# Final down-projection: each contraction tile split into two 64-row halves that run as paired row tiles on the tensor engine

A Trainium2 kernel in raw Bass, reviewed for correctness before it was run.

## The reference

~~~python
import math
import jax, jax.numpy as jnp
from jax import lax
import numpy as np
D_MODEL = 1024
BATCH = 1
SEQ = 256
DEPTH = 2
N_MIXERS = 2
MIX_WIDTH = 2 * D_MODEL
EPS = 1e-6
MEM_LEN = 256
MEM_HEADS = 4
MEM_WIDTH = MIX_WIDTH // 4
MEM_HEAD_DIM = MEM_WIDTH // MEM_HEADS
SSD_HEAD_DIM = 64
SSD_INNER = MIX_WIDTH - MEM_WIDTH
SSD_HEADS = SSD_INNER // SSD_HEAD_DIM
SSD_GROUPS = 4
SSD_HEADS_PER_GROUP = SSD_HEADS // SSD_GROUPS
SSD_STATE = 128
SSD_CONV = 4
SSD_CHUNK = 128
SSD_CONV_DIM = SSD_INNER + 2 * SSD_GROUPS * SSD_STATE
SSD_IN = SSD_INNER + SSD_CONV_DIM + SSD_HEADS + MEM_WIDTH
SB_HEAD_DIM = 128
SB_WIDTH = MIX_WIDTH - MEM_WIDTH
SB_HEADS = SB_WIDTH // SB_HEAD_DIM
SB_BLOCK = 128
SB_IN = 3 * SB_WIDTH + MEM_WIDTH
FFN_HIDDEN = ((-(-8 * D_MODEL // 3) + 255) // 256) * 256
N_SSD_LAYERS = (DEPTH + 1) // 2
N_SB_LAYERS = DEPTH // 2
kernel_name = "hybrid_ssd_stickbreak_memxattn_trunk"
def _rmsnorm(x, g):
    xf = x.astype(jnp.float32)
    y = xf * lax.rsqrt(jnp.mean(xf * xf, axis=-1, keepdims=True) + EPS)
    return (y * g.astype(jnp.float32)).astype(x.dtype)
def _swiglu(h, w_gate_up, w_down):
    g, u = jnp.split(h @ w_gate_up, 2, axis=-1)
    return (jax.nn.silu(g) * u) @ w_down
def _memory_attention(q, mem_n, w_kv, q_g, k_g):
    b, s = q.shape[:2]
    m = mem_n.shape[1]
    q = _rmsnorm(q.reshape(b, s, MEM_HEADS, MEM_HEAD_DIM), q_g)
    k, v = jnp.split(mem_n @ w_kv, 2, axis=-1)
    k = _rmsnorm(k.reshape(b, m, MEM_HEADS, MEM_HEAD_DIM), k_g)
    v = v.reshape(b, m, MEM_HEADS, MEM_HEAD_DIM)
    scores = jnp.einsum("bshd,bmhd->bhsm", q, k).astype(jnp.float32) * (MEM_HEAD_DIM ** -0.5)
    p = jax.nn.softmax(scores, axis=-1).astype(v.dtype)
    o = jnp.einsum("bhsm,bmhd->bshd", p, v)
    return o.reshape(b, s, MEM_WIDTH)
def _causal_depthwise_conv(u, w, bias):
    c = u.shape[-1]
    out = lax.conv_general_dilated(
        u, w[:, None, :].astype(u.dtype), window_strides=(1,),
        padding=[(SSD_CONV - 1, 0)], dimension_numbers=("NWC", "WIO", "NWC"),
        feature_group_count=c)
    return out + bias
def _ssd_chunked(xs, dt, a, bm, cm):
    b, s = xs.shape[:2]
    nc = s // SSD_CHUNK
    L, G, R, P, N = SSD_CHUNK, SSD_GROUPS, SSD_HEADS_PER_GROUP, SSD_HEAD_DIM, SSD_STATE
    f32 = jnp.float32
    xdt = (xs.astype(f32) * dt[..., None]).reshape(b, nc, L, G, R, P)
    da = (dt * a).reshape(b, nc, L, G, R)
    bm = bm.astype(f32).reshape(b, nc, L, G, N)
    cm = cm.astype(f32).reshape(b, nc, L, G, N)
    cs = jnp.cumsum(da, axis=2)
    causal = jnp.tril(jnp.ones((L, L), dtype=bool))[:, :, None, None]
    seg = jnp.where(causal, cs[:, :, :, None] - cs[:, :, None, :], -jnp.inf)
    w_intra = jnp.einsum("bclgn,bcsgn->bclsg", cm, bm)[..., None] * jnp.exp(seg)
    y_diag = jnp.einsum("bclsgr,bcsgrp->bclgrp", w_intra, xdt)
    decay_to_end = jnp.exp(cs[:, :, -1:] - cs)
    chunk_states = jnp.einsum("bclgn,bclgr,bclgrp->bcgrpn", bm, decay_to_end, xdt)
    chunk_decay = jnp.exp(cs[:, :, -1])
    def step(state, inp):
        st, dec = inp
        return state * dec[..., None, None] + st, state
    h0 = jnp.zeros((b, G, R, P, N), f32)
    _, h_in = lax.scan(step, h0, (jnp.moveaxis(chunk_states, 1, 0), jnp.moveaxis(chunk_decay, 1, 0)))
    h_in = jnp.moveaxis(h_in, 0, 1)
    y_off = jnp.einsum("bclgn,bcgrpn->bclgrp", cm, h_in) * jnp.exp(cs)[..., None]
    return (y_diag + y_off).reshape(b, s, SSD_HEADS, P)
def _ssd_mix(h, mem_n, w_in, conv_w, conv_b, dt_bias, a_log, d_skip, norm_g, w_out,
             mem_w_kv, mq_g, mk_g):
    b, s, _ = h.shape
    proj = h @ w_in
    z, xbc, dt_raw, q_mem = jnp.split(
        proj, [SSD_INNER, SSD_INNER + SSD_CONV_DIM, SSD_INNER + SSD_CONV_DIM + SSD_HEADS], axis=-1)
    xbc = jax.nn.silu(_causal_depthwise_conv(xbc, conv_w, conv_b))
    xs, bm, cm = jnp.split(xbc, [SSD_INNER, SSD_INNER + SSD_GROUPS * SSD_STATE], axis=-1)
    dt = jax.nn.softplus(dt_raw.astype(jnp.float32) + dt_bias.astype(jnp.float32))
    a = -jnp.exp(a_log.astype(jnp.float32))
    xs = xs.reshape(b, s, SSD_HEADS, SSD_HEAD_DIM)
    y = _ssd_chunked(xs, dt, a,
                     bm.reshape(b, s, SSD_GROUPS, SSD_STATE),
                     cm.reshape(b, s, SSD_GROUPS, SSD_STATE))
    y = y + d_skip.astype(jnp.float32)[:, None] * xs.astype(jnp.float32)
    y = y.reshape(b, s, SSD_INNER) * jax.nn.silu(z.astype(jnp.float32))
    gs = SSD_INNER // SSD_GROUPS
    y = _rmsnorm(y.reshape(b, s, SSD_GROUPS, gs), norm_g.reshape(SSD_GROUPS, gs))
    y = y.reshape(b, s, SSD_INNER).astype(h.dtype)
    o_mem = _memory_attention(q_mem, mem_n, mem_w_kv, mq_g, mk_g)
    return jnp.concatenate([y, o_mem], axis=-1) @ w_out
def _stick_breaking(q, k, v):
    seq = q.shape[1]
    scale = SB_HEAD_DIM ** -0.5
    outs = []
    for blk in range(seq // SB_BLOCK):
        t0 = blk * SB_BLOCK
        end = t0 + SB_BLOCK
        qb, kb, vb = q[:, t0:end], k[:, :end], v[:, :end]
        z = jnp.einsum("bthd,bshd->bhts", qb, kb).astype(jnp.float32) * scale
        causal = jnp.arange(end)[None, :] < jnp.arange(t0, end)[:, None]
        log_1m = jnp.where(causal, jax.nn.log_sigmoid(-z), 0.0)
        log_survive = lax.cumsum(log_1m, axis=3, reverse=True) - log_1m
        w = jnp.where(causal, jnp.exp(jax.nn.log_sigmoid(z) + log_survive), 0.0)
        outs.append(jnp.einsum("bhts,bshd->bthd", w.astype(vb.dtype), vb))
    return jnp.concatenate(outs, axis=1)
def _sb_mix(h, mem_n, w_in, q_g, k_g, w_out, mem_w_kv, mq_g, mk_g):
    b, s, _ = h.shape
    q, k, v, q_mem = jnp.split(h @ w_in, [SB_WIDTH, 2 * SB_WIDTH, 3 * SB_WIDTH], axis=-1)
    shp = (b, s, SB_HEADS, SB_HEAD_DIM)
    q = _rmsnorm(q.reshape(shp), q_g)
    k = _rmsnorm(k.reshape(shp), k_g)
    o = _stick_breaking(q, k, v.reshape(shp)).reshape(b, s, SB_WIDTH)
    o_mem = _memory_attention(q_mem, mem_n, mem_w_kv, mq_g, mk_g)
    return jnp.concatenate([o, o_mem], axis=-1) @ w_out
def setup_inputs(seed: int = 0) -> dict:
    key = jax.random.key(seed)
    ks = jax.random.split(key, 24)
    nrm = jax.random.normal
    res_scale = 1.0 / math.sqrt(2 * DEPTH)
    dt = jnp.exp(jax.random.uniform(ks[10], (N_SSD_LAYERS, SSD_HEADS))
                 * (math.log(0.1) - math.log(0.001)) + math.log(0.001))
    return {
        "x": nrm(ks[0], (BATCH, SEQ, D_MODEL), jnp.float32),
        "mem": nrm(ks[1], (BATCH, MEM_LEN, D_MODEL), jnp.float32),
        "mix_norm_g": 1.0 + 0.02 * nrm(ks[2], (DEPTH, D_MODEL)),
        "ffn_norm_g": 1.0 + 0.02 * nrm(ks[3], (DEPTH, D_MODEL)),
        "mem_norm_g": 1.0 + 0.02 * nrm(ks[4], (D_MODEL,)),
        "mem_w_kv": nrm(ks[5], (DEPTH, D_MODEL, 2 * MEM_WIDTH)) * D_MODEL ** -0.5,
        "mem_q_norm_g": 1.0 + 0.02 * nrm(ks[6], (DEPTH, MEM_HEAD_DIM)),
        "mem_k_norm_g": 1.0 + 0.02 * nrm(ks[7], (DEPTH, MEM_HEAD_DIM)),
        "ssd_w_in": nrm(ks[8], (N_SSD_LAYERS, D_MODEL, SSD_IN)) * D_MODEL ** -0.5,
        "ssd_conv_w": nrm(ks[9], (N_SSD_LAYERS, SSD_CONV, SSD_CONV_DIM)) * SSD_CONV ** -0.5,
        "ssd_conv_b": 0.02 * nrm(ks[11], (N_SSD_LAYERS, SSD_CONV_DIM)),
        "ssd_dt_bias": dt + jnp.log(-jnp.expm1(-dt)),
        "ssd_a_log": jnp.log(jax.random.uniform(ks[12], (N_SSD_LAYERS, SSD_HEADS), minval=1.0, maxval=16.0)),
        "ssd_d": 1.0 + 0.02 * nrm(ks[13], (N_SSD_LAYERS, SSD_HEADS)),
        "ssd_norm_g": 1.0 + 0.02 * nrm(ks[14], (N_SSD_LAYERS, SSD_INNER)),
        "ssd_w_out": nrm(ks[15], (N_SSD_LAYERS, MIX_WIDTH, D_MODEL)) * MIX_WIDTH ** -0.5 * res_scale,
        "sb_w_in": nrm(ks[16], (N_SB_LAYERS, D_MODEL, SB_IN)) * D_MODEL ** -0.5,
        "sb_q_norm_g": 1.0 + 0.02 * nrm(ks[17], (N_SB_LAYERS, SB_HEAD_DIM)),
        "sb_k_norm_g": 1.0 + 0.02 * nrm(ks[18], (N_SB_LAYERS, SB_HEAD_DIM)),
        "sb_w_out": nrm(ks[19], (N_SB_LAYERS, MIX_WIDTH, D_MODEL)) * MIX_WIDTH ** -0.5 * res_scale,
        "ffn_w_gate_up": nrm(ks[20], (DEPTH, D_MODEL, 2 * FFN_HIDDEN)) * D_MODEL ** -0.5,
        "ffn_w_down": nrm(ks[21], (DEPTH, FFN_HIDDEN, D_MODEL)) * FFN_HIDDEN ** -0.5 * res_scale,
    }
def reference(x, mem, mix_norm_g, ffn_norm_g, mem_norm_g, mem_w_kv, mem_q_norm_g, mem_k_norm_g,
              ssd_w_in, ssd_conv_w, ssd_conv_b, ssd_dt_bias, ssd_a_log, ssd_d, ssd_norm_g, ssd_w_out,
              sb_w_in, sb_q_norm_g, sb_k_norm_g, sb_w_out, ffn_w_gate_up, ffn_w_down):
    mem_n = _rmsnorm(mem, mem_norm_g)
    for i in range(DEPTH):
        j = i // N_MIXERS
        h = _rmsnorm(x, mix_norm_g[i])
        if i % N_MIXERS == 0:
            mix = _ssd_mix(h, mem_n, ssd_w_in[j], ssd_conv_w[j], ssd_conv_b[j], ssd_dt_bias[j],
                           ssd_a_log[j], ssd_d[j], ssd_norm_g[j], ssd_w_out[j],
                           mem_w_kv[i], mem_q_norm_g[i], mem_k_norm_g[i])
        else:
            mix = _sb_mix(h, mem_n, sb_w_in[j], sb_q_norm_g[j], sb_k_norm_g[j], sb_w_out[j],
                          mem_w_kv[i], mem_q_norm_g[i], mem_k_norm_g[i])
        x = x + mix
        x = x + _swiglu(_rmsnorm(x, ffn_norm_g[i]), ffn_w_gate_up[i], ffn_w_down[i])
    return x
_drawn_inputs = setup_inputs
def setup_inputs(seed=0):
    import zlib
    import numpy as np
    out = dict(_drawn_inputs(seed))
    spreads = {}
    factors = {'mix_norm_g': 3.895,
     'ffn_norm_g': 5.524,
     'mem_norm_g': 8.0,
     'mem_q_norm_g': 8.0,
     'mem_k_norm_g': 8.0,
     'ssd_conv_b': 4.892,
     'ssd_d': 180.96,
     'ssd_norm_g': 6.254,
     'sb_q_norm_g': 93.487,
     'sb_k_norm_g': 35.147}
    for name, (base, spread) in spreads.items():
        noise = np.random.default_rng([zlib.crc32(name.encode()), seed]).standard_normal(out[name].shape)
        drawn = base * np.exp(spread * noise) if base else spread * noise
        out[name] = __import__('jax').numpy.asarray(drawn.astype(out[name].dtype))
    for name, factor in factors.items():
        out[name] = (out[name] * factor).astype(out[name].dtype)
    return out
~~~

## The kernel before

This version passed the check below.

Parts that the change does not touch are left out, as marked.

~~~python
from contextlib import ExitStack
import concourse.bass as bass
from concourse import mybir
P = 128
SEQ, D, MEM = 256, 1024, 256
TOK = SEQ // P
KT = D // P
MIX = 2 * D
MEM_W = MIX // 4
MEM_HEADS = 4
INNER = MIX - MEM_W
GROUPS, STATE, HP = 4, 128, 64
HEADS = INNER // HP
HPG = HEADS // GROUPS
GW = INNER // GROUPS
CONV = 4
CONV_DIM = INNER + 2 * GROUPS * STATE
SB_HEADS = INNER // P
FFN = ((-(-8 * D // 3) + 255) // 256) * 256
EPS = 1e-6
FT = CONV_DIM // P
MT = MIX // P
HT = FFN // P
SCALE = float(P) ** -0.5
RING = 4
COLS = 512
UNIT_KT = 4
QM0 = INNER + CONV_DIM
DTQ = (HEADS + MEM_W) // 2
XB = INNER
# ... lines 31 to 38 left out
FFN_BLOCKS = FFN // 256
FFN_PAIRS = (FFN_BLOCKS + 1) // 2
OUT0_ROWS = [12, 0, 14, 2, 4, 6, 8, 10]
OUT1_ROWS = [12, 14, 0, 2, 4, 6, 8, 10]
DOWN_ROWS = list(range(0, HT, 2))
# ... lines 44 to 51 left out
UNITS = U_DOWN1 + len(DOWN_ROWS)
U_SEG = 17
# ... lines 54 to 61 left out
GC = [(g, c) for g in range(GROUPS) for c in range(TOK)]
HEAD_NORMS = ["qm0", "km0", "km1", "qm1", "k0", "k1", "k2", "q0", "q1", "q2"]
PLAN = {u: [] for u in range(-1, UNITS)}
# ... lines 65 to 159 left out
NO_BANK = ("ksq", "kq", "kg", "gate", "silu", "seg", "segm", "pn", "dt", "memsq", "memnorm", "sps", "zd", "hn", "hr", "hm", "tq", "ts")
EARLY, MIDDLE = ("seg", "pn", "zd", "sps", "hn"), ("segm",)
USES = {s: i for i, s in enumerate(s for u in sorted(PLAN) for s in PLAN[u] if s[0] not in NO_BANK)}
NAT = {"B": ("xb", 0, 1), "qm0": ("hT", "qm0", 1), "C": ("xb", 1, 1), "xs0": ("xb", 2, 1),
       "xs1": ("xb", 3, 1), "xs2": ("xb", 4, 1), "km0": ("hT", "km0", 1), "km1": None}
NAT.update({n: ("hT", n, 1) for n in ("qm1", "k0", "k1", "k2", "q0", "q1", "q2")})
NAT_ORDER = list(NAT)
assert HEAD_NORMS == [n for n in NAT_ORDER if n[0] in "kq"]
CONV_TILES = [12, 16, 0, 4, 8]
def trunk(nc, x, mem, mix_norm_g, ffn_norm_g, mem_norm_g, mem_w_kv, mem_q_norm_g, mem_k_norm_g,
# ... lines 170 to 172 left out
    ACT, ALU, AX = mybir.ActivationFunctionType, mybir.AluOpType, mybir.AxisListType
    ctx = ExitStack()
    with ctx:
        def sb(name, shape, dt=F):
            return ctx.enter_context(nc.sbuf_tensor(name, shape, dt))
        def under(specs):
            guards = [nc.sbuf_tensor(*s) for s in specs]
# ... lines 180 to 183 left out
        UW = UNIT_KT * COLS
# ... lines 185 to 200 left out
        ROWS_A, ROWS_B = 80 + 20 + 8, 16 + 12 + 6
# ... lines 202 to 251 left out
        acc = [[ctx.enter_context(nc.psum_tensor(f"acc{i}{j}", [P, COLS], F)) for j in range(2)]
               for i in range(2)]
        bank = [ctx.enter_context(nc.psum_tensor(f"bank{i}", [P, COLS], F)) for i in range(4)]
        cs_rows = nc.dram_tensor("cs_rows", (TOK * GROUPS, HPG * P), F, kind="Internal").ap()
        sems = {}
        def S(name):
            if name not in sems:
                sems[name] = ctx.enter_context(nc.semaphore(name))
# ... lines 260 to 273 left out
        SRC = []
# ... lines 275 to 284 left out
        LANDED = []
        for u, (src, _) in enumerate(SRC):
            LANDED.append((LANDED[u - RING] if u >= RING else 0) + 16 * (2 if isinstance(src, list) else 1))
        FIRST = [(0, 1), (1, 2), (2, 4)]
        PIECES = [u if u < 2 else 1 for u in range(UNITS)]
        PIECES[1] = 2
        def split_count(u, piece):
            return sum(PIECES[:u]) + piece + 1
        def piece_cols(u, piece):
            n = SRC[u][1] // PIECES[u]
            return slice(piece * n, (piece + 1) * n)
        def wait_landed(eng, u, piece):
            if piece == 0:
                eng.wait_ge(raw_landed[u % RING], LANDED[u])
            else:
                eng.wait_ge(S(f"raw_rest{u}"), 16)
        ENDS = {}
# ... lines 302 to 311 left out
        for u in sorted(ENDS):
            kind, a = ENDS[u][:2]
            done_before[a] = total
            total += 3 if kind == "rows" else 1
        def wait_acc(eng, u, j, rows_j=None):
            kind, a = ENDS[u][:2]
            if j == (3 if kind == "rows" else 1):
                eng.wait_ge(unit_used, u + 1)
            else:
                eng.wait_ge(acc_done, done_before[a] + j + 1)
        ROWS_AT = [A_OUT0, A_DOWN0, A_OUT1, A_DOWN1]
        MODE = {}
# ... lines 324 to 344 left out
        BLOCK_ACC = {n: A_IN0 + i for i, (n, _, _) in enumerate(IN0)}
# ... lines 346 to 350 left out
        def whole(ap, k):
            return ap.unsqueeze(1).broadcast_to([P, k, ap.shape[1]])
        def heads_of(c, g, n=HPG, first=0):
            at = c * HEADS + g * HPG + first
            return slice(at, at + n)
# ... lines 356 to 359 left out
        MIX_G = ROWS_A + ROWS_B
        XT_GAIN = [MIX_G, ROWS_A, MIX_G + KT, ROWS_A + KT, 100]
        NORM_G = ROWS_A + 16
        MQ, MK, SQ_, SK_ = ROWS_A + 28, ROWS_A + 30, ROWS_A + 32, ROWS_A + 33
# ... lines 364 to 378 left out
        SC_ORDER = [(l, hp, t) for l in range(2) for hp in range(2) for t in range(TOK)]
        block = ctx.enter_context(nc.Block())
        @block.sync
        def _(sp):
# ... lines 383 to 417 left out
            for u in range(2, UNITS):
# ... lines 419 to 422 left out
                if u >= RING:
                    sp.wait_ge(unit_used, u - RING + 1)
                srcs = src if isinstance(src, list) else [src]
                dst = raw[u % RING][:, 0:n].rearrange("p (t g n) -> p t g n", t=srcs[0].shape[1], g=len(srcs))
                for g, part in enumerate(srcs):
                    sp.dma_start(dst[:, :, g, :], part).then_inc(raw_landed[u % RING], 16)
                if u == 8 + RING:
                    cs_out()
# ... lines 431 to 525 left out
        def _(act):
# ... lines 527 to 536 left out
            def split_piece(v, piece):
                c = piece_cols(v, piece)
                wait_landed(act, v, piece)
                f(hi[v % RING][:, c], raw[v % RING][:, c]).then_inc(hi_ready, 1)
            def split_to(u):
                while split_at[0] < min(u, UNITS):
# ... lines 543 to 564 left out
            def end_block(u, a, name, width):
# ... lines 566 to 570 left out
                if name == "qm1":
                    act.wait_ge(S("rstd"), 4)
                if name in NAT_ORDER and NAT_ORDER.index(name) >= 2:
                    user = NAT[NAT_ORDER[NAT_ORDER.index(name) - 2]]
                    if user:
# ... lines 576 to 578 left out
                for t in range(TOK):
                    wait_acc(act, u, t)
                    ps, r = acc[a % 2][t], rs[:, t:t + 1]
                    if name == "dtq0":
                        link(f(dtv[:, t * HEADS:(t + 1) * HEADS], ps[:, 0:HEADS], scale=r))
# ... lines 584 to 586 left out
                    elif name[0] == "z":
                        j = int(name[1])
                        last = f(zs[:, t, j * COLS:(j + 1) * COLS], ps[:], ACT.Silu if j else ACT.Copy, scale=r)
                    elif name[:2] == "vm":
                        last = f(vm[int(name[2])][:, t, :], ps[:], scale=r)
                    elif name[0] == "v":
                        j = int(name[1])
                        last = f(vn[:, t, j * COLS:(j + 1) * COLS], ps[:], scale=r)
                    else:
                        last = f(natb(name)[:, t, :], ps[:], scale=r)
                    last.then_inc(acc_free[a % 2], 1)
                name = "qm0" if name == "dtq1" else name
                if name in HEAD_NORMS and name != "km1":
                    wait_acc_read(act, a, 1)
                    wait_acc_read(act, a - 1, 1)
# ... lines 602 to 633 left out
            def conv_silu(i, h):
                wait_read(act, ("xb", i, h))
                if i >= 3 and h == 0:
                    wait_full(act, ("xsn", i - 3, 1))
                dst = bcT[:, 4 * i + 2 * h:4 * i + 2 * h + 2, :] if i < 2 else xsT[:, 2 * h:2 * h + 2, :]
                f(dst, conv[h][:], ACT.Silu).then_inc(S("conv_silu"), 1)
            def steps(step):
# ... lines 641 to 680 left out
                elif kind == "xsn":
                    _, j, t = step
                    wait_full(act, step)
                    read(step, f(y[:, t, j * COLS:(j + 1) * COLS], T(step)[:]))
                elif kind == "Bn":
                    wait_full(act, step)
# ... lines 687 to 698 left out
                elif kind == "gate":
                    half = step[1]
                    if half == 0:
                        wait_acc_read(act, BLOCK_ACC["z0"], 1)
                        for t in range(TOK):
                            f(zs[:, t, 0:COLS], zs[:, t, 0:COLS], ACT.Silu).then_inc(S("z_silu"), 1)
                    for g in (2 * half, 2 * half + 1):
                        act.wait_ge(S("gated"), g + 1)
# ... lines 707 to 718 left out
                elif kind == "sc":
                    _, l, hp, t = step
                    i = SC_ORDER.index((l, hp, t))
                    if l == 1 and hp == t == 0:
                        act.preload_act_table_set("natural_log_exp_and_others")
                    act.wait_ge(S("score_max"), i + 1)
# ... lines 725 to 776 left out
            for u in range(-1, UNITS):
                if u == -1 or u in ENDS and ENDS[u][0] == "rows":
                    if u == UNITS - 1:
                        break
                    if u == -1:
                        first_inputs()
                    else:
                        for t in range(TOK):
                            split_to(u + 2 + t)
                            for step in PLAN[u]:
                                if step[0] == "xT" and step[2] == t:
                                    steps(step)
                        split_to(u + 4)
# ... lines 790 to 792 left out
                    if u in (U_FFN0 - 1, U_FFN1 - 1):
                        act.preload_act_table_set("silu_and_others")
                    continue
                for step in PLAN[u]:
                    if step[0] in EARLY:
# ... lines 798 to 802 left out
                if u in ENDS:
# ... lines 804 to 806 left out
                    elif kind == "ffn":
# ... lines 808 to 810 left out
                        for t in range(TOK):
                            wait_acc(act, u, t)
                            f(sg[:, j % 2, t, :], acc[a % 2][t][:, 0:256], ACT.Silu,
                              scale=rstd_x[2 * l + 1][:, t:t + 1]).then_inc(S("gate_silu"), 1)
                for step in PLAN[u]:
                    if step[0] not in EARLY + MIDDLE:
                        steps(step)
            for t in range(TOK):
                for h in range(2):
                    act.wait_ge(S("x_added"), 13 + 2 * t + h)
                    c = slice(h * COLS, (h + 1) * COLS)
                    act.dma_start(out[0, t * P:(t + 1) * P, c], xr[:, t, c]).then_inc(S("out_written"), 16)
            act.wait_ge(S("out_written"), 64)
        @block.vector
        def _(dve):
# ... lines 826 to 832 left out
            def split_piece(w, piece):
                c = piece_cols(w, piece)
                dve.wait_ge(hi_ready, split_count(w, piece))
                v.tensor_tensor(lo[w % RING][:, c], raw[w % RING][:, c],
                                hi[w % RING][:, c].bitcast(F), ALU.subtract).then_inc(lo_ready, 1)
            def split_to(u):
                while split_at[0] < min(u, UNITS):
# ... lines 840 to 842 left out
            def rsqrt(dst, ssq, n, count, done, nth):
                a, h, t = v8[:, 0:n], h8[:, 0:n], t8[:, 0:n]
                link(v.tensor_scalar(a, ssq, 1.0 / count, EPS, ALU.mult, ALU.add))
                link(v.tensor_scalar(t.bitcast(I32), a.bitcast(I32), 1, None, ALU.logical_shift_right))
                link(v.tensor_scalar(h, a, -0.5, None, ALU.mult))
                link(v.tensor_scalar(dst.bitcast(I32), t.bitcast(I32), -1.0, float(0x5f3759df), ALU.mult, ALU.add))
                for i in range(3):
# ... lines 850 to 865 left out
            def input_lo(step):
                mem_, (t, h) = step[0] == "memT", step[-2:]
                sl = (slice(None), slice(4 * h, 4 * h + 4), slice(t * P, (t + 1) * P))
                dve.wait_ge(S("aT_hi"), xt_index(step) + 1)
                read(step, v.tensor_tensor((mT_lo if mem_ else aT_lo)[sl], gained(step),
                                           (mT_hi if mem_ else aT_hi)[sl].bitcast(F), ALU.subtract))
            def input_tile(first):
                halves = [first[:-1] + (h,) for h in range(2)]
                for step in halves:
                    input_gain(step)
# ... lines 876 to 887 left out
            def steps(step):
                kind = step[0]
                if kind == "par" and step[1] == 0:
                    wait_full(dve, step)
                    read(step, v.tensor_copy(vcol[:, MIX_G:MIX_G + 16], T(step)[:, 0:16]))
                    wait_read(dve, step)
                elif kind == "par":
# ... lines 895 to 897 left out
                    wait_read(dve, step)
                    link(v.tensor_scalar(gq_scaled, vcol[:, SQ_:SQ_ + 1], SCALE, None, ALU.mult))
                elif kind == "memT" and step[2] == 0:
                    input_tile(step)
                elif kind == "dt":
# ... lines 903 to 918 left out
                elif kind == "xb":
# ... lines 920 to 923 left out
                    for tap in (1, 2, 3):
                        for q in range(2):
                            c_ = conv[n % 2][:, q, tap:SEQ]
                            last = v.scalar_tensor_tensor(c_, T(step)[:, q * SEQ:(q + 1) * SEQ - tap],
                                                          conv_w(3 - tap, ft + q), c_, ALU.mult, ALU.add)
                            if tap == 3 and q == 1:
                                read(step, last)
                            elif q == 1:
# ... lines 932 to 971 left out
                elif kind == "gate":
# ... lines 973 to 977 left out
                    for g in (2 * half, 2 * half + 1):
                        s = slice(g * GW, (g + 1) * GW)
                        v.tensor_tensor(y[:, :, s], y[:, :, s], zs[:, :, s], ALU.mult).then_inc(S("gated"), 1)
                    dve.wait_ge(S("y_ssq"), TOK * 2 * (half + 1))
# ... lines 982 to 995 left out
                elif kind == "sc":
# ... lines 997 to 1000 left out
                    if i >= 2:
                        wait_read(dve, ("sc",) + SC_ORDER[i - 2])
                    v.tensor_scalar(mx[:, 2 * (i % 2):2 * (i % 2) + 2], rsum, -SCALE, None,
                                    ALU.mult).then_inc(S("score_max"), 1)
                    dve.wait_ge(S("score_max"), i + 1)
# ... lines 1006 to 1014 left out
                elif kind == "mo":
                    _, l, hp = step
                    dve.wait_ge(S("mo_hi"), 2 * l + hp + 1)
                    s = slice(12 + 2 * hp, 14 + 2 * hp)
                    read(step, v.tensor_tensor(oT_lo[l][:, s, :].rearrange("p h t -> p (h t)"), T(step)[:],
                                               oT_hi[l][:, s, :].bitcast(F).rearrange("p h t -> p (h t)"),
                                               ALU.subtract))
                elif kind == "tq":
                    _, l, p, b = step
                    n = FFN_PAIRS * l + p
                    if b == 0:
                        for j in pair_blocks(p):
                            wait_acc_read(dve, (A_FFN0, A_FFN1)[l] + j, 1)
                        if n:
                            dve.wait_ge(S("pair_lo"), FFN_BLOCKS * l + 2 * p)
                    rows = un[:].rearrange("p j q t n -> p (j q t) n")
                    cols_ = uT[:].rearrange("p j q t n -> p (j q t) n")
                    k, m = 8 * (p % 2), 4 * len(pair_blocks(p))
                    for a in range(4):
                        last = v.transpose(cols_[32 * b:32 * b + 32, 0:m, 32 * a:32 * a + 32],
                                           rows[32 * a:32 * a + 32, k:k + m, 32 * b:32 * b + 32])
                    last.then_inc(S("u_squares"), 1)
                elif kind == "ts":
                    _, l, p = step
                    for i, j in enumerate(pair_blocks(p)):
                        dve.wait_ge(S("pair_hi"), FFN_BLOCKS * l + j + 1)
                        s = slice(4 * p + 2 * i, 4 * p + 2 * i + 2)
                        v.tensor_tensor(uT_lo[:, s, :].rearrange("p k t -> p (k t)"),
                                        uT[:, i].rearrange("p q t n -> p (q t n)"),
# ... lines 1044 to 1065 left out
                elif kind == "kq":
                    b = step[1]
                    if b == 0:
                        dve.wait_ge(S("nat_normed"), HEAD_NORMS.index("km1") + 1)
                    rows = natb("km1")[:].rearrange("p t (h n) -> p t h n", n=P)
                    cols_ = kmT[1][:].rearrange("p h (t n) -> p t h n", n=P)
                    for a in range(4):
                        last = v.transpose(cols_[32 * b:32 * b + 32, :, :, 32 * a:32 * a + 32],
                                           rows[32 * a:32 * a + 32, :, :, 32 * b:32 * b + 32])
                    last.then_inc(S("keys_turned"), 1)
                elif kind == "hr":
# ... lines 1077 to 1096 left out
            for u in range(-1, UNITS):
                if u == -1:
                    steps(("par", 0))
                    first_inputs()
                    row_norm(0, 1)
                    continue
                if u in ENDS and ENDS[u][0] == "rows":
                    i = ENDS[u][2] + 1
                    split_to(u + 2)
                    for t in range(TOK):
                        for h in range(2):
                            wait_acc(dve, u, 2 * t + h)
                            xs_ = xr[:, t, h * COLS:(h + 1) * COLS]
                            v.tensor_tensor(xs_, acc[(ENDS[u][1] + t) % 2][h][:], xs_,
                                            ALU.add).then_inc(S("x_added"), 1)
                        split_to(u + 2 + t)
                        if u < UNITS - 1:
                            input_tile(("xT", i, t, 0))
                    if u < UNITS - 1:
                        split_to(u + 4)
                        row_norm(i, i + 2)
                    continue
                for step in PLAN[u]:
                    if step[0] in EARLY:
# ... lines 1121 to 1125 left out
                if u in ENDS:
                    kind, a = ENDS[u][:2]
                    name = ENDS[u][2]
                    if kind == "ffn":
# ... lines 1130 to 1135 left out
                        for t in range(TOK):
                            dve.wait_ge(S("gate_silu"), TOK * n + t + 1)
                            v.scalar_tensor_tensor(un[:, j % 4, :, t, :],
                                                   acc[a % 2][t][:, 256:512].rearrange("p (q n) -> p q n", q=2),
                                                   rstd_x[2 * l + 1][:, t:t + 1],
                                                   sg[:, j % 2, t, :].rearrange("p (q n) -> p q n", q=2),
# ... lines 1142 to 1146 left out
        def _(pe):
            mm = nc.tensor.matmul
            def begin(step):
                i = USES[step]
                if i >= 4:
                    pe.wait_ge(bank_read[i % 4], i // 4)
                return bank[i % 4]
            def tr(dst, src):
                return nc.tensor.transpose(dst, src, ident[:])
            def products(ps, stat_hi, stat_lo, mov_hi, mov_lo, first, last):
                mm(ps, stat_hi, mov_lo, start=first, stop=False)
                mm(ps, stat_hi, mov_hi, start=False, stop=False)
                return mm(ps, stat_lo, mov_hi, start=False, stop=last)
            def wait_acc_free(a, j):
                b = a - 2
                if b < 0:
                    return
                if b in MODE:
                    _, i, t = MODE[b]
                    pe.wait_ge(S("x_added"), 4 * i + 2 * t + j + 1)
                else:
                    wait_acc_read(pe, b, j)
            def col_products(u, a, half, t, width, act_hi, act_lo, ks=range(UNIT_KT)):
                s = u % RING
                if half == 0 and ks[0] == 0:
                    wait_acc_free(a, t)
                per = UNIT_KT // PIECES[u]
                for k in ks:
                    if k % per == 0:
                        pe.wait_ge(lo_ready, split_count(u, k // per))
                    kt = half * UNIT_KT + k
                    tt, w = slice(t * P, (t + 1) * P), slice(k * width, (k + 1) * width)
                    last = products(acc[a % 2][t][:, 0:width], act_hi[:, kt, tt], act_lo[:, kt, tt],
                                    hi[s][:, w], lo[s][:, w], kt == 0, kt == KT - 1)
                return last
            def row_products(u, a, kt0, t, first, final, act_hi, act_lo):
                s = u % RING
                pe.wait_ge(lo_ready, split_count(u, 0))
                for h in range(2):
                    if first:
                        wait_acc_free(a + t, h)
                    for k in range(2):
                        tt, w = slice(t * P, (t + 1) * P), slice(k * D + h * COLS, k * D + (h + 1) * COLS)
                        last = products(acc[(a + t) % 2][h][:], act_hi[:, kt0 + k, tt], act_lo[:, kt0 + k, tt],
                                        hi[s][:, w], lo[s][:, w], first and k == 0, final and k == 1)
                    if final and (t, h) != (1, 1):
                        last.then_inc(acc_done, 1)
                return last
            def steps(step):
                kind = step[0]
                if kind in NO_BANK:
                    return
                b = begin(step)
                if kind == "par" and step[1] == 0:
                    pe.wait_ge(S("gain_landed"), 16)
                    pe.wait_ge(S("masks"), 4)
                    last = nc.tensor.transpose(b[:, 0:16], vrow[0:16, 2, :], ident[0:16, 0:16])
                elif kind == "par":
                    pe.wait_ge(S("vectors_landed"), 144)
                    pe.wait_ge(S("masks"), 4)
                    nc.tensor.transpose(b[:, 0:ROWS_A], vrow[0:ROWS_A, 0, :], ident[0:ROWS_A, 0:ROWS_A])
                    last = nc.tensor.transpose(b[:, P:P + ROWS_B], vrow[0:ROWS_B, 1, :], ident[0:ROWS_B, 0:ROWS_B])
                elif kind == "xT":
                    _, p, t, h = step
                    if p == 0:
                        pe.wait_ge(S(f"x_landed{t}{h}"), 16)
                    else:
                        pe.wait_ge(S("x_added"), 4 * (p - 1) + 2 * t + h + 1)
                    for k in range(4):
                        last = tr(b[:, k * P:(k + 1) * P], xr[:, t, (4 * h + k) * P:(4 * h + k + 1) * P])
                elif kind == "memT":
                    _, t, h = step
                    pe.wait_ge(S("mem_landed"), 32)
                    for k in range(4):
                        last = tr(b[:, k * P:(k + 1) * P], memn[:, t, (4 * h + k) * P:(4 * h + k + 1) * P])
                elif kind == "cs":
                    pe.wait_ge(S("da"), 1)
                    mm(b[:, 0:2 * HEADS], tle[:], da, start=True, stop=True)
                    last = mm(b[:, 2 * HEADS:3 * HEADS], ones[:], da[:, 0:HEADS], start=True, stop=True)
                elif kind == "csT":
                    wait_read(pe, ("cs",))
                    last = nc.tensor.transpose(b[0:TOK * HEADS, 0:P], cs, ident[:])
                elif kind == "hT":
                    _, name, h = step
                    pe.wait_ge(S("nat_normed"), HEAD_NORMS.index(name) + 1)
                    for q in range(2):
                        for t in range(TOK):
                            c0 = (2 * h + q) * P
                            last = tr(b[:, q * SEQ + t * P:q * SEQ + (t + 1) * P], natb(name)[:, t, c0:c0 + P])
                elif kind == "xb":
                    _, i, h = step
                    name = ["B", "C", "xs0", "xs1", "xs2"][i]
                    wait_acc_read_all(BLOCK_ACC[name])
                    for q in range(2):
# ... lines 1241 to 1252 left out
                elif kind == "G":
                    pe.wait_ge(S("conv_silu"), 4)
                    for q in range(2):
                        g = 2 * step[1] + q
                        for c in range(2):
                            o = (2 * q + c) * P
                            last = mm(b[:, o:o + P], bcT[:, g, c * P:(c + 1) * P], bcT[:, 4 + g, c * P:(c + 1) * P],
                                      start=True, stop=True)
                elif kind == "yd":
# ... lines 1262 to 1265 left out
                    for j in range(HPG // 2):
                        for e in range(2):
                            last = mm(b[:, j * P:(j + 1) * P], segs[i % 3][:, 2 * j + e, :], xpad[:, c, 2 * j + e, :],
                                      start=(e == 0), stop=(e == 1))
                elif kind == "st":
                    g = step[1]
                    pe.wait_ge(S("xdte"), g + 1)
                    wait_read(pe, ("Bn",))
                    last = mm(b[:, 0:GW], bn[:, g, :], xdte[:], start=True, stop=True)
                elif kind == "yo":
                    g = step[1]
                    wait_read(pe, ("st", g))
                    last = mm(b[:, 0:GW], bcT[:, 4 + g, P:SEQ], state[:], start=True, stop=True)
                elif kind == "yT":
                    j = step[1]
# ... lines 1281 to 1285 left out
                elif kind == "sc":
# ... lines 1287 to 1293 left out
                    for h in range(2):
                        hh = 2 * hp + h
                        last = mm(b[:, h * MEM:(h + 1) * MEM], qmT(l, 2 * hp)[:, h, t * P:(t + 1) * P], kmT[l][:, hh, :],
                                  start=True, stop=True)
                elif kind == "pT":
# ... lines 1299 to 1304 left out
                elif kind == "mo":
# ... lines 1306 to 1309 left out
                    for h in range(2):
                        c0 = (2 * hp + h) * P
                        for m in range(2):
                            last = mm(b[:, h * SEQ:(h + 1) * SEQ], vm[l][:, m, c0:c0 + P], pmT[l][:, h, m, :],
                                      start=(m == 0), stop=(m == 1))
                elif kind == "z":
                    h = step[1]
                    for n in ("k", "q"):
                        wait_read(pe, ("hT", f"{n}{h // 4}", h % 4 // 2))
                    mm(b[:, 0:SEQ], kT[:, h, 0:P], qT[:, h, :], start=True, stop=True)
                    last = mm(b[:, SEQ:SEQ + P], kT[:, h, P:SEQ], qT[:, h, P:SEQ], start=True, stop=True)
                elif kind == "C":
                    h = step[1]
# ... lines 1323 to 1325 left out
                    n = SEQ if h % 2 == 0 else P
                    c = slice(0, SEQ) if h % 2 == 0 else slice(SEQ, SEQ + P)
                    sums_ = b[:, 0:2 * n].rearrange("p (h t) -> p h t", t=n)
                    for i, part in enumerate(sp_parts):
                        last = mm(sums_, tgt_r[:], part[:, :, c], start=(i == 0), stop=(h % 2 == 1 and i == 1))
                    if h % 2 == 0:
                        for i, part in enumerate(sp_parts):
                            last = mm(sums_[:, :, P:SEQ], ones_r[:], part[:, :, SEQ:SEQ + P], start=False, stop=(i == 1))
                elif kind == "O":
                    h = step[1]
                    w = lsb[:, h % 4]
                    pe.wait_ge(S("w_masked"), h // 2 * 2 + 2)
                    if h % 4 == 0:
                        wait_acc_read_all(BLOCK_ACC[f"v{h // 4}"])
                    mm(b[:, 0:SEQ], vn[:, 0, h * P:(h + 1) * P], w[:, 0:SEQ], start=True, stop=False)
                    last = mm(b[:, P:SEQ], vn[:, 1, h * P:(h + 1) * P], w[:, SEQ:SEQ + P], start=False, stop=True)
                filled(step, last)
            def wait_acc_read_all(a):
                for t in range(TOK):
                    wait_acc_read(pe, a, t)
            def inputs_ready(p, t):
                for h in range(2):
                    wait_read(pe, ("memT", t, h) if p == 4 else ("xT", p, t, h))
            def first_block(u, a, width, act_hi, act_lo):
                def whole_products(t, *ks):
                    pe.wait_ge(S("hg"), t + 1)
                    for k in ks:
                        wait_first(pe, k)
                        last = mm(acc[a % 2][t][:, 0:width], gained(("xT", 0, t, 0))[:, k, :],
                                  raw[0][:, k * width:(k + 1) * width], start=(k == 0), stop=False)
                    return last
                whole_products(0, 0)
# ... lines 1358 to 1364 left out
                steps(("xT", 0, 1, 1))
                whole_products(1, 3).then_inc(unit_used, 1)
                for step in PLAN[u]:
                    steps(step)
                wait_read(pe, ("xT", 0, 0, 1))
                col_products(u + 1, a, 1, 0, width, act_hi, act_lo).then_inc(acc_done, 1)
                wait_read(pe, ("xT", 0, 1, 1))
                col_products(u + 1, a, 1, 1, width, act_hi, act_lo).then_inc(unit_used, 1)
                for step in PLAN[u + 1]:
                    steps(step)
            def column_phase(u0, a0, p, widths, memory=()):
                for i, width in enumerate(widths):
                    u, a = u0 + 2 * i, a0 + i
                    operand = (mT_hi, mT_lo) if i in memory else (aT_hi, aT_lo)
                    if p == i == 0:
                        first_block(u, a, width, *operand)
                        continue
                    if i == 0:
                        inputs_ready(p, 0)
                        col_products(u, a, 0, 0, width, *operand)
                        for h in range(2):
                            steps(("xT", p, 1, h))
                        col_products(u + 1, a, 1, 0, width, *operand).then_inc(acc_done, 1)
                        inputs_ready(p, 1)
                        col_products(u, a, 0, 1, width, *operand).then_inc(unit_used, 1)
                        for step in PLAN[u]:
                            steps(step)
                        col_products(u + 1, a, 1, 1, width, *operand).then_inc(unit_used, 1)
                        for step in PLAN[u + 1]:
                            steps(step)
                        continue
                    if memory and i == min(memory):
                        for t in range(TOK):
                            inputs_ready(4, t)
                    for half in range(2):
                        last = col_products(u + half, a, half, 0, width, *operand)
                        if half == 1:
                            last.then_inc(acc_done, 1)
                        col_products(u + half, a, half, 1, width, *operand).then_inc(unit_used, 1)
                        for step in PLAN[u + half]:
                            steps(step)
            def wait_rows(step):
                if step[0] == "gated":
                    pe.wait_ge(S("pair_lo"), FFN_BLOCKS * step[1] + step[2] + 1)
                else:
                    wait_read(pe, step)
            def row_phase(u0, a0, p, rows, needs, act_hi, act_lo):
                def part(i, t):
                    return row_products(u0 + i, a0, rows[i], t, i == 0, i == len(rows) - 1, act_hi, act_lo)
                n = len(rows)
                for i in range(n - 2):
                    for step in needs(rows[i]):
                        wait_rows(step)
                    part(i, 0)
                    part(i, 1).then_inc(unit_used, 1)
                    for step in PLAN[u0 + i]:
                        steps(step)
                for i in (n - 2, n - 1):
                    for step in needs(rows[i]):
                        wait_rows(step)
                    part(i, 0)
                part(n - 2, 1).then_inc(unit_used, 1)
                for h in range(2 if p else 0):
                    steps(("xT", p, 0, h))
                part(n - 1, 1).then_inc(unit_used, 1)
            def keep_warm(n):
                for _ in range(n):
                    mm(acc[1][0][:, 0:P], ones[:], ones[:], start=True, stop=True)
            pe.wait_ge(S("ones_made"), 1)
            keep_warm(5)
            steps(("par", 0))
            steps(("xT", 0, 0, 0))
            keep_warm(2)
            column_phase(U_IN0, A_IN0, 0, [b[2] for b in IN0], [i for i, b in enumerate(IN0) if b[0][1:2] == "m"])
            row_phase(U_OUT0, A_OUT0, 1, OUT0_ROWS,
                      lambda kt: [("mo", 0, (kt - 12) // 2)] if kt >= 12 else [("yT", kt // 2)], oT_hi0, oT_lo0)
            column_phase(U_FFN0, A_FFN0, 1, [COLS] * FFN_BLOCKS)
            row_phase(U_DOWN0, A_DOWN0, 2, DOWN_ROWS, lambda kt: [("gated", 0, kt // 2)], uT_hi, uT_lo)
            column_phase(U_IN1, A_IN1, 2, [b[2] for b in IN1])
            row_phase(U_OUT1, A_OUT1, 3, OUT1_ROWS,
                      lambda kt: [("mo", 1, (kt - 12) // 2)] if kt >= 12 else [("O", kt), ("O", kt + 1)],
                      oT_hi1, oT_lo1)
            column_phase(U_FFN1, A_FFN1, 3, [COLS] * FFN_BLOCKS)
            row_phase(U_DOWN1, A_DOWN1, None, DOWN_ROWS, lambda kt: [("gated", 1, kt // 2)], uT_hi, uT_lo)
_INS = ["x", "mem", "mix_norm_g", "ffn_norm_g", "mem_norm_g", "mem_w_kv", "mem_q_norm_g", "mem_k_norm_g",
        "ssd_w_in", "ssd_conv_w", "ssd_conv_b", "ssd_dt_bias", "ssd_a_log", "ssd_d", "ssd_norm_g", "ssd_w_out",
        "sb_w_in", "sb_q_norm_g", "sb_k_norm_g", "sb_w_out", "ffn_w_gate_up", "ffn_w_down"]
def kernel(**inputs):
    import numpy as np
    import concourse.bacc as bacc
    from concourse.bass_utils import run_bass_kernel_spmd
    nc = bacc.Bacc("TRN2", target_bir_lowering=False, num_devices=1)
    arrays, args = {}, []
    for name in _INS:
        a = np.ascontiguousarray(inputs[name])
        arrays[f"in_{name}"] = a
        args.append(nc.dram_tensor(f"in_{name}", a.shape, mybir.dt.from_np(a.dtype), kind="ExternalInput").ap())
    out = nc.dram_tensor("out", (1, SEQ, D), mybir.dt.float32, kind="ExternalOutput").ap()
    trunk(nc, *args, out)
    return run_bass_kernel_spmd(nc, [arrays], core_ids=[0]).results[0]["out"]
~~~

## The change

In the last row phase (`U_DOWN1`, `p is None`), every 128-deep product of all but the last two units becomes two 64-deep products, one on partitions 0-63 and one on 64-127. The two halves of a pair occupy different row groups of the array and feed different accumulators: the top half serves token tile `t` while the bottom half serves `1 - t`. The aim is that weight loading and streaming in one row group overlap with work in the other. The last two units keep the full-depth products, so the finishing order and the residual-add handshake stay as they were.

~~~diff
--- before.py
+++ after.py
@@ -1191,8 +1191,25 @@
                                         hi[s][:, w], lo[s][:, w], first and k == 0, final and k == 1)
                     if final and (t, h) != (1, 1):
                         last.then_inc(acc_done, 1)
                 return last
+            def half_row_products(u, a, kt0, first, final, act_hi, act_lo):
+                s, top, low = u % RING, slice(0, P // 2), slice(P // 2, P)
+                pe.wait_ge(lo_ready, split_count(u, 0))
+                if first:
+                    for t in range(TOK):
+                        for h in range(2):
+                            wait_acc_free(a + t, h)
+                for k in range(2):
+                    for i, (act, w) in enumerate(((act_hi, lo[s]), (act_hi, hi[s]), (act_lo, hi[s]))):
+                        for t in range(TOK):
+                            for h in range(2):
+                                c = slice(k * D + h * COLS, k * D + (h + 1) * COLS)
+                                opening, closing = first and k == i == 0, final and k == 1 and i == 2
+                                for rows, tt in ((top, t), (low, 1 - t)):
+                                    last = mm(acc[(a + tt) % 2][h][:], act[rows, kt0 + k, tt * P:(tt + 1) * P],
+                                              w[rows, c], start=opening and t == 0, stop=closing and t == 1)
+                return last
             def steps(step):
                 kind = step[0]
                 if kind in NO_BANK:
                     return
@@ -1414,8 +1431,11 @@
                 n = len(rows)
                 for i in range(n - 2):
                     for step in needs(rows[i]):
                         wait_rows(step)
+                    if p is None:
+                        half_row_products(u0 + i, a0, rows[i], i == 0, False, act_hi, act_lo).then_inc(unit_used, 1)
+                        continue
                     part(i, 0)
                     part(i, 1).then_inc(unit_used, 1)
                     for step in PLAN[u0 + i]:
                         steps(step)
~~~

## The check

The check is the build for the chip, then a run in the instruction-level simulator with its race detector on. The run must end, and the outputs must be finite and agree with the reference within bounds. The ways it can end:

A. it passes
B. a data race: two accesses to the same memory (SBUF, PSUM or DRAM) that nothing orders, a PSUM bank conflict among them
C. a semaphore race: a wait that different increments can meet, or an increment or clear that is not ordered with a wait and can change what the wait sees
D. deadlock or hang: instructions wait on each other for ever, whether the build finds the cycle, the simulator stops, or the run times out
E. NaN or inf turns up in an output or on the way
F. wrong values: finite, but they differ from the reference by more than the check allows
G. a read of memory that was never written or still holds another tile's data, or an access out of bounds
H. the build refuses the kernel: no space, an operand or instruction that the hardware rules do not allow, or a check of the builder such as low-precision accumulation
I. the chip stops the program with an error

## The review, before the run

**Row tiles and PSUM banks.** This is the riskiest part. The Trainium skill's PSUM page says that different row tiles must not write one bank × quadrant at the same time. Per product and `k`, and up to the parity of `a`, the loop issues:

- t=0, h=0: top→acc0[0], low→acc1[0]
- t=0, h=1: top→acc0[1], low→acc1[1]
- t=1, h=0: top→acc1[0], low→acc0[0]
- t=1, h=1: top→acc1[1], low→acc0[1]

The two members of a pair always differ in bank. A bank next meets the other row tile at least three instructions later. For example, low→acc1[0] is second and top→acc1[0] is fifth, with a full top product between them on the fifth's own row group.

Across products, low→acc0[1] is eighth and the next top→acc0[1] is eleventh. The spacing comes from issue order alone, with no semaphore. A detector that treated row tiles as unordered streams would object here. The TensorE page says matmuls start and end in program order, which supports the code.

**Start flags.** `start=opening and t == 0`, with `opening` meaning first unit, `k == 0`, `i == 0`. At t=0 the top half opens acc0[h] and the low half opens acc1[h]. At t=1 both add. Each of the four banks is opened exactly once, by its first product, over 128 output partitions × 512 columns. No later start clears a partial sum. `final` is always False here, and the closing products stay in `row_products`, which sees `first` False.

**Coverage of the sum.** For each `k`, three operand pairs, `h` and token tile, both `top` and `low` appear once. `act[rows, kt0 + k, tt * P:(tt + 1) * P]` goes to `acc[(a + tt) % 2][h]`, the mapping used by `row_products`. Weight columns `k * D + h * COLS` also match. Only the rounding order of the sum changes.

**Bank reuse.** The first unit calls `wait_acc_free(a + t, h)` for all four banks before any product. These wait for the last two FFN blocks. The old code made the same waits before unit 0's `unit_used` increment, so no new cycle appears.

**Ring buffers.** `pe.wait_ge(lo_ready, split_count(u, 0))` covers `hi` and `lo`, since the DVE subtraction waits on `hi_ready`. `PIECES[u]` is 1 here, so one wait suffices. `unit_used` still rises once per unit, on the last product issued. With in-order completion, the top half before it is done too.

**Counts.** FFN is 2816, so HT is 22, `DOWN_ROWS` has 11 entries and 9 units take the new path. That gives 9 increments, plus two from the unchanged tail, 11 as before. `acc_done` is touched only in the unchanged last unit.

**Skipped plan steps.** The `continue` drops `PLAN[u0 + i]` on PE. PE returns at once for `NO_BANK` kinds, and `tq` and `ts` are among them. Every bank-using kind visible feeds OUT0, OUT1 or an earlier column phase, and `xT` does not occur with `p` None. The plan itself is not shown, but a bank step this late would have no consumer.

**Activation readiness.** `wait_rows` still precedes each unit: `pair_lo >= FFN_BLOCKS * step[1] + step[2] + 1`.

**Operand legality.** Stationary and moving operands both start at partition 0 or 64 with 64 rows, a legal row position, and the output starts at partition 0. The operands appear to be a rounded 4-byte float type. No earlier product visible in the kernel starts at partition 64, so a builder restriction on row-tiling that type is possible, though no page states one.

**Names.** The loop variable `act` and local `rows` are private to the helper.

The place deserving least trust is the unsynchronised sharing of one bank by both row tiles; operand legality comes next.

A 0.76, B 0.10, C 0.01, D 0.02, E 0.01, F 0.02, G 0.01, H 0.06, I 0.01

Forecast: A

## The result

The version failed with a data race.

~~~text
PsumBankConflict: PSUM bank conflict (core 0): PE WRITE(acc10) and the earlier PE WRITE(acc10) both use PSUM bank 2, partitions 0-31, and nothing orders them: the earlier instruction is PE instruction #3311 and engine PE is only synchronized with PE instructions through #3309. PSUM collision: two Tensor Engine matmuls from different row tiles (stationary operands at SBUF partitions 64 and 0, tiling mode 64x128) write the same PSUM bank quadrant (partitions 0-127 and 0-127) without ordering. The PE array runs different row tiles of one tiling mode concurrently; on trn2 this is NRT error 1004 (PSUM_COLLISION) at 4 or more fp32 columns per matmul and silently wrong sums at 1-2 columns. Order the two with a semaphore wait, or put them on different banks. (neuron-cc's scheduler fences such pairs, in a pass concourse does not run; Tile serializes the accesses to each PSUM bank.)
Prior Instruction I-7346 :  PE Matmult out=[dt.float32@acc10_set:[[512, 128], [1, 512]]] in=[dt.float32r@lo3_set+131072:[[2048, 64], [1, 512]], dt.float32r@uT_hi_set+360576:[[5632, 64], [1, 128]]] start_tensor_calc=True stop_tensor_calc=False tile_size=(64, 128) tile_position=(64, 0) 
Current Instruction I-7349 :  PE Matmult out=[dt.float32@acc10_set:[[512, 128], [1, 512]]] in=[dt.float32r@lo3_set:[[2048, 64], [1, 512]], dt.float32r@uT_hi_set+128:[[5632, 64], [1, 128]]] start_tensor_calc=False stop_tensor_calc=False tile_size=(64, 128) tile_position=(0, 0) 
~~~

## The repair

A later version passed the same check. Against the failing version:

~~~diff
--- before.py
+++ after.py
@@ -1186,34 +1186,40 @@
                     if first:
                         wait_acc_free(a + t, h)
                     for k in range(2):
                         tt, w = slice(t * P, (t + 1) * P), slice(k * D + h * COLS, k * D + (h + 1) * COLS)
                         last = products(acc[(a + t) % 2][h][:], act_hi[:, kt0 + k, tt], act_lo[:, kt0 + k, tt],
                                         hi[s][:, w], lo[s][:, w], first and k == 0, final and k == 1)
                     if final and (t, h) != (1, 1):
                         last.then_inc(acc_done, 1)
                 return last
-            def half_row_products(u, a, kt0, first, final, act_hi, act_lo):
-                s, top, low = u % RING, slice(0, P // 2), slice(P // 2, P)
+            def half_row_products(u, a, kt0, n, act_hi, act_lo):
+                s, upper, lower = u % RING, slice(0, P // 2), slice(P // 2, P)
                 pe.wait_ge(lo_ready, split_count(u, 0))
-                if first:
-                    for t in range(TOK):
-                        for h in range(2):
-                            wait_acc_free(a + t, h)
-                for k in range(2):
-                    for i, (act, w) in enumerate(((act_hi, lo[s]), (act_hi, hi[s]), (act_lo, hi[s]))):
-                        for t in range(TOK):
-                            for h in range(2):
-                                c = slice(k * D + h * COLS, k * D + (h + 1) * COLS)
-                                opening, closing = first and k == i == 0, final and k == 1 and i == 2
-                                for rows, tt in ((top, t), (low, 1 - t)):
-                                    last = mm(acc[(a + tt) % 2][h][:], act[rows, kt0 + k, tt * P:(tt + 1) * P],
-                                              w[rows, c], start=opening and t == 0, stop=closing and t == 1)
+                for swap in range(TOK):
+                    for h in range(2):
+                        if swap:
+                            pe.wait_ge(S("half_group"), 3 * n + h + 1)
+                        elif n == 0:
+                            for t in range(TOK):
+                                wait_acc_free(a + t, h)
+                        elif h == 0:
+                            pe.wait_ge(S("half_group"), 3 * n)
+                        else:
+                            pe.wait_ge(unit_used, u)
+                        for k in range(2):
+                            c = slice(k * D + h * COLS, k * D + (h + 1) * COLS)
+                            for i, (act, w) in enumerate(((act_hi, lo[s]), (act_hi, hi[s]), (act_lo, hi[s]))):
+                                for t, rows in ((swap, upper), (1 - swap, lower)):
+                                    last = mm(acc[(a + t) % 2][h][:], act[rows, kt0 + k, t * P:(t + 1) * P],
+                                              w[rows, c], start=n == swap == k == i == 0, stop=False)
+                        if (swap, h) != (1, 1):
+                            last.then_inc(S("half_group"), 1)
                 return last
             def steps(step):
                 kind = step[0]
                 if kind in NO_BANK:
                     return
                 b = begin(step)
                 if kind == "par" and step[1] == 0:
                     pe.wait_ge(S("gain_landed"), 16)
                     pe.wait_ge(S("masks"), 4)
@@ -1427,19 +1433,19 @@
                     wait_read(pe, step)
             def row_phase(u0, a0, p, rows, needs, act_hi, act_lo):
                 def part(i, t):
                     return row_products(u0 + i, a0, rows[i], t, i == 0, i == len(rows) - 1, act_hi, act_lo)
                 n = len(rows)
                 for i in range(n - 2):
                     for step in needs(rows[i]):
                         wait_rows(step)
                     if p is None:
-                        half_row_products(u0 + i, a0, rows[i], i == 0, False, act_hi, act_lo).then_inc(unit_used, 1)
+                        half_row_products(u0 + i, a0, rows[i], i, act_hi, act_lo).then_inc(unit_used, 1)
                         continue
                     part(i, 0)
                     part(i, 1).then_inc(unit_used, 1)
                     for step in PLAN[u0 + i]:
                         steps(step)
                 for i in (n - 2, n - 1):
                     for step in needs(rows[i]):
                         wait_rows(step)
                     part(i, 0)
~~~

## Why

The fault is the loop order in `half_row_products`, which has no wait inside it. For each `k` and each operand pair `i`, the code runs `for t in range(TOK)`, `for h in range(2)`, and then `for rows, tt in ((top, t), (low, 1 - t))`. At `t` = 0 the low half writes `acc[(a + 1) % 2][h]`. At `t` = 1 the top half writes that same bank. The only PE waits before this in a unit are on `pair_lo`, from `wait_rows`, and on `lo_ready`, plus the `wait_acc_free` calls in the first unit. Those cover operands and earlier users of the banks, not the two row halves against each other.

The message fits the opening of the first unit, with `a` even. The first five matmuls are:

1. top, `t` = 0, `h` = 0, into acc00
2. low, `t` = 0, `h` = 0, into acc10
3. top, `t` = 0, `h` = 1, into acc01
4. low, `t` = 0, `h` = 1, into acc11
5. top, `t` = 1, `h` = 0, into acc10

The prior instruction has tile position (64, 0). Its moving operand is at `lo3_set+131072`, which is 64 rows of 2048. Its stationary operand is at `uT_hi_set+360576`, which is 64 × 5632 + 128, so row 64 and token tile 1. It has `start_tensor_calc=True`. That is matmul 2.

The current instruction has tile position (0, 0), moving operand `lo3_set` and stationary operand `uT_hi_set+128`. That is row 0, token tile 1, column half 0, with no start: matmul 5. The names I-7346 and I-7349 are three apart, as the count requires.

It is also the first place where a bank written by one row tile is written by the other. The detector treats row tiles of one tiling mode as concurrent, so position in the PE queue is not ordering. PE was synchronised with itself only through #3309, and the earlier write is #3311.

The old order repeats the exchange constantly. The row halves change banks between `t` = 0 and `t` = 1 of every product, and again at the next product. The start flags, operand slices and counts are not involved.

The repair does two things that belong together. It moves the exchange outermost: `for swap in range(TOK)`, then `h`, then all `k` and operand pairs. Within one (swap, h) group of 2 × 3 × 2 = 12 matmuls, `upper` always writes one bank and `lower` another. Then it puts a semaphore wait at every exchange:

- With `swap` = 1, `half_group` must reach `3 * n + h + 1`, which is the end of group (0, h) on the same two banks.
- With `swap` = 0, `h` = 0 and `n` > 0, it must reach `3 * n`, which is the end of group (1, 0) of the previous unit.
- With `swap` = 0, `h` = 1 and `n` > 0, `pe.wait_ge(unit_used, u)` covers group (1, 1) of the previous unit, which is why that group does not increment `half_group`.

Each increment sits on a matmul earlier in the same queue, so no wait can block itself. This is real ordering, not a way round the check. Regrouping alone would leave the exchanges unordered; its effect is to reduce them to at most four per unit (two in the first), each needing one wait.

Renaming `top` and `low`, dropping the `first` and `final` arguments, and making the `wait_acc_free` calls per `h` do not touch the fault. The start condition still opens each of the four banks once.

Not settled: whether the old order with a wait at every exchange would pass (not run), and what the failing version's output values would have been, since the run stopped at the conflict.

## On a chip

The Trainium skill's PSUM page says that writes from different row tiles of one tiling mode into one bank × quadrant raise error 1004 at 4 or more fp32 columns, and that software must order them; these matmuls write 512 columns. Harm needs the two writes to overlap in time, and here another top-half product stands between them on the same row group, so whether this order would collide on silicon is not shown (not run).

## The review in hindsight

The review found the exact pair and then dismissed it: "For example, low→acc1[0] is second and top→acc1[0] is fifth". That is the pair in the message. It even wrote "A detector that treated row tiles as unordered streams would object here", yet chose A with B at 0.10.

The step that went wrong is "The TensorE page says matmuls start and end in program order, which supports the code." Starting in order and ending in order does not mean that one matmul ends before the next starts. Overlap of the two row groups is the purpose of the change. The rule the review had just cited leaves that ordering to software, so spacing by issue order does not meet it.

The diff alone showed the gap: no `wait_ge` stands between the `t` = 0 and `t` = 1 matmuls, and the check includes a race detector.

The doubt about operand legality was unfounded, since the repaired version builds with 64-row float32r operands at partition 64. The coverage, start-flag and unit-count work was sound.

## What to carry to other kernels

When a matmul is split into row tiles, list for every PSUM bank which row tile writes it, in issue order. At each point where the row tile changes within one tiling mode on one bank × quadrant, look for a semaphore wait that covers the last matmul of the previous one, or an explicit drain; queue order and distance on the same engine do not count. Group the loop so that a row tile keeps its bank for as long as possible, which leaves few exchanges to guard.
